# A change to a kernel

A Trainium2 kernel in raw Bass. Each change is traced through the code before it is run; then its result is given, and at the end why.

## The inputs

From the reference program:

~~~python
D_MODEL = 1024
BATCH = 1
SEQ = 512
DEPTH = 1
HEAD_DIM = 64
D_MIX = D_MODEL
N_FOX = (3 * D_MIX // 8) // HEAD_DIM
N_MOBA = (3 * D_MIX // 8) // HEAD_DIM
D_FOX = N_FOX * HEAD_DIM
D_MOBA = N_MOBA * HEAD_DIM
D_LRU = D_MIX - D_FOX - D_MOBA
LRU_GROUP = HEAD_DIM
N_LRU_GROUPS = D_LRU // LRU_GROUP
N_OUT_HEADS = D_MIX // HEAD_DIM
Q_BLOCK = 128
MOBA_BLOCK = 256
MOBA_TOPK = 3
MOBA_Q_CHUNK = 64
CONV_WIDTH = 4
LRU_C = 8.0
D_FF = -(-8 * D_MODEL // (3 * 256)) * 256
ALPHA = (2 * DEPTH) ** 0.25
BETA = (8 * DEPTH) ** -0.25
LN_EPS = 1e-5
RMS_EPS = 1e-6
NEG = -1e30
IN_SIZES = [D_FOX, D_FOX, D_FOX, N_FOX,
            D_MOBA, D_MOBA, D_MOBA,
            D_LRU, D_LRU]
N_IN = sum(IN_SIZES)
IN_SPLITS = [int(s) for s in np.cumsum(IN_SIZES)[:-1]]
kernel_name = "hymba_fox_moba_rglru_deepnorm"
~~~

The reference program's inputs, by name, type and shape:

~~~text
x: float32 [1, 512, 1024]
w_in: float32 [1, 1024, 2822]
b_fgate: float32 [1, 6]
conv_w: float32 [1, 4, 256]
conv_b: float32 [1, 256]
w_rgate: float32 [1, 4, 64, 64]
b_rgate: float32 [1, 256]
w_igate: float32 [1, 4, 64, 64]
b_igate: float32 [1, 256]
lru_lambda: float32 [1, 256]
out_norm_g: float32 [1, 1024]
w_out: float32 [1, 1024, 1024]
ln1_g: float32 [1, 1024]
ln1_b: float32 [1, 1024]
w_ffn_gate: float32 [1, 1024, 2816]
w_ffn_up: float32 [1, 1024, 2816]
w_ffn_down: float32 [1, 2816, 1024]
ln2_g: float32 [1, 1024]
ln2_b: float32 [1, 1024]
~~~

## The kernel

This version passes the check below. Parts that the changes do not touch are left out, as marked.

~~~python
import math
from contextlib import ExitStack
import concourse.bass as bass
from concourse import mybir
def hymba_layer(nc, x, w_in, b_fgate, conv_w, conv_b, w_rgate, b_rgate, w_igate, b_igate, lru_lambda,
                out_norm_g, w_out, ln1_g, ln1_b, w_ffn_gate, w_ffn_up, w_ffn_down, ln2_g, ln2_b, out):
    F32 = mybir.dt.float32
    F32R = mybir.dt.float32r
    ALU = mybir.AluOpType
    ACT = mybir.ActivationFunctionType
    P = 128
    _, S, D = x.shape
    DC = D // P
    ST = S // P
    NFOX = b_fgate.shape[1]
    DH = w_rgate.shape[2]
    DLRU = conv_b.shape[1]
    DFOX = NFOX * DH
    DMOBA = D - DLRU - DFOX
    F = w_ffn_gate.shape[2]
    FT = F // P
    CW = conv_w.shape[1]
    H2 = S
    PAIRS = (DFOX + DMOBA) // P
    FOXP = DFOX // P
    MOBAP = DMOBA // P
    LT = DLRU // P
    YT = D // P
    ALPHA = 2 ** 0.25
    SCALE = 1.0 / math.sqrt(DH)
    BIG = 1e30
    LRU_C = 8.0
    LN_EPS = 1e-5
    RMS_EPS = 1e-6
    BN = 512
    C_FQ, C_FK, C_FV, C_FF = 0, DFOX, 2 * DFOX, 3 * DFOX
    C_MQ = C_FF + NFOX
    C_MK = C_MQ + DMOBA
    C_MV = C_MK + DMOBA
    C_LX = C_MV + DMOBA
    C_LG = C_LX + DLRU
    U_FF = 2 * LT
    U_QKV = U_FF + 1
    U_OUT = U_QKV + 3 * PAIRS
    U_FFN = U_OUT + YT
    U_DOWN = U_FFN + 2 * FT
    SLOTS = 4
# ... lines 48 to 54 left out
    NORMS = YT
# ... lines 56 to 59 left out
    def sb(stack, name, shape, dt=F32):
        return stack.enter_context(nc.sbuf_tensor(name, shape, dt))
    def sem(name):
        return ctx.enter_context(nc.semaphore(name))
# ... lines 64 to 69 left out
    gb = sb(common, "gb", [P, 2, D])
    ident = sb(common, "ident", [P, P])
# ... lines 72 to 76 left out
    q_hi = sb(mix, "q_hi", [P, 2, S], F32R)
    q_lo = sb(mix, "q_lo", [P, 2, S], F32R)
    k_hi = sb(mix, "k_hi", [P, 2, S], F32R)
    k_lo = sb(mix, "k_lo", [P, 2, S], F32R)
# ... lines 81 to 86 left out
    yn = sb(mix, "yn", [P, YT, S])
    mask = sb(mix, "mask", [P, S])
    blockmean = sb(mix, "blockmean", [P, P])
    gate_w = sb(mix, "gate_w", [P, 2 * LT, P])
    par_rows = sb(mix, "par_rows", [P, P])
    par = sb(mix, "par", [P, 32])
    lam = sb(mix, "lam", [P, 8, LT])
    fox_q = sb(mix, "fox_q", [P, 2, S], F32R)
    fox_g = sb(mix, "fox_g", [P, S], F32R)
    fox_k = sb(mix, "fox_k", [P, S], F32R)
    onehot = sb(mix, "onehot", [P, NFOX])
    bf = sb(mix, "bf", [NFOX, 1])
# ... lines 99 to 101 left out
    lru = ExitStack()
    xb = sb(lru, "xb", [P, LT, CW - 1 + S])
    ri = sb(lru, "ri", [P, 2, LT, S])
    xc = sb(lru, "xc", [P, LT, S])
    a_t = sb(lru, "a_t", [P, LT, S])
    th = sb(lru, "th", [P, LT, S])
    lg = sb(lru, "lg", [P, LT, S])
    lru.close()
    att = ExitStack()
    PT_STRIDE = S - P
    PT_COLS = (ST - 1) * PT_STRIDE + S
# ... lines 113 to 122 left out
    silu = sb(ffn, "silu", [P, 2, S])
    z = sb(ffn, "z", [P, 2, D])
    ffn.close()
    fg = yn[0:NFOX, 2:YT, :]
    psum = ctx.enter_context(nc.psum_tensor("psum", [P, 8, H2], F32))
    B_SCORE, B_TRANS, B_OUT = 2, 4, 6
    x_in = [sem(f"x_in{g}") for g in range(ST)]
    raw_in = [sem(f"raw_in{i}") for i in range(SLOTS)]
    par_in = sem("par_in")
    gate_in = sem("gate_in")
    gb_in = sem("gb_in")
    pad_made = sem("pad_made")
    ident_made = sem("ident_made")
    consts_made = sem("consts_made")
    pool_step = sem("pool_step")
    x_tr = sem("x_tr")
    x_hi_done = sem("x_hi_done")
    x_lo_done = sem("x_lo_done")
# ... lines 141 to 143 left out
    par_tr = sem("par_tr")
    par_done = sem("par_done")
# ... lines 146 to 151 left out
    logexp_done = sem("logexp_done")
    log_decay_done = sem("log_decay_done")
    ff_read = sem("ff_read")
    fox_ready = sem("fox_ready")
    fox_q_done = sem("fox_q_done")
    lru_done = sem("lru_done")
    sq_done = sem("sq_done")
# ... lines 159 to 161 left out
    q_hi_done = sem("q_hi_done")
    k_hi_done = sem("k_hi_done")
    q_lo_done = sem("q_lo_done")
    k_lo_done = sem("k_lo_done")
# ... lines 166 to 169 left out
    scores = sem("scores")
# ... lines 171 to 191 left out
    root_arg = sem("root_arg")
    root_done = sem("root_done")
# ... lines 194 to 206 left out
    def f32(ap):
        return ap.bitcast(F32)
    def unit(u):
        return u % SLOTS
    def score_no(p, i, h):
        return (p * ST + i) * 2 + h + 1
    def by_key(buf, h, i):
        row = buf[:, h, i * P:(i + 1) * P]
        return bass.AP(row.tensor, row.offset, [row.ap[0], [PT_STRIDE, i + 1], [1, P]])
    def blocks(bank, n):
        return psum[:, bank, 0:n * P].rearrange("p (j c) -> p j c", c=P)
    def heads(part):
        return vv[:, :, :, part * DH:(part + 1) * DH]
    def v_blocks():
        return psum[:, B_TRANS, :].rearrange("p (t h c) -> p t h c", t=ST, h=2)
    def wait_y(eng, n):
        if n < LT:
            eng.wait_ge(lru_done, n + 1)
        else:
            eng.wait_ge(half_added, 2 * (n - LT) + 2)
    R_CONV, R_CONVB, R_BR = 0, CW * LT, (CW + 1) * LT
    R_BI, R_LAM, R_G = R_BR + LT, R_BR + 2 * LT, R_BR + 3 * LT
    NPAR = R_G + YT
    PAR_DMAS = 7
    DOWN_TURNS = (FT - 6) // 4
    ATANH = [1.0 / (2 * n + 1) for n in range(1, 9)]
    block = ctx.enter_context(nc.Block())
    @block.sync
    def _(sp):
        def load(u, dst, src):
            if u >= SLOTS:
                sp.wait_ge(w_lo_done, u - SLOTS + 1)
            sp.dma_start(dst, src).then_inc(raw_in[unit(u)], 16)
        def by_chunk(u):
            return raw[:, unit(u), :].rearrange("p (c n) -> p c n", c=DC)
        W = D // ST
        for g in range(ST):
            sp.dma_start(x_nat[:, :, g * W:(g + 1) * W], x_v[:, :, g * W:(g + 1) * W]).then_inc(x_in[g], 16)
            if g == 0:
                load(0, by_chunk(0), w_in_v[:, :, proj_col[0]:proj_col[0] + P])
        for u in range(1, U_OUT):
            load(u, by_chunk(u), w_in_v[:, :, proj_col[u]:proj_col[u] + P])
        for n, m in enumerate(out_tiles):
            load(U_OUT + n, raw[:, unit(U_OUT + n), :], w_out[0, m * P:(m + 1) * P, :])
        with sp.Fori(0, FT // 2) as it:
            for k in range(4):
                u = U_FFN + k
                sp.wait_ge(w_lo_done, it * 4 + (u - SLOTS + 1))
                sp.dma_start(by_chunk(u), (gate_v, up_v)[k % 2][:, :, bass.ds(it * (2 * P) + (k // 2) * P, P)])\
                  .then_inc(raw_in[unit(u)], 16)
        for i, v in enumerate((ln2_g, ln2_b)):
            sp.wait_ge(x1_done, ST)
            sp.dma_start(gb[:, i, :], v[0].partition_broadcast(P)).then_inc(gb_in, 16)
        for f in range(FT):
            load(U_DOWN + f, raw[:, unit(U_DOWN + f), :], w_ffn_down[0, f * P:(f + 1) * P, :])
        for s in range(ST):
            sp.wait_ge(out_ready, s + 1)
            sp.dma_start(out_v[:, s, :], z[:, s % 2, :]).then_inc(out_stored[s % 2], 16)
        for b in range(2):
            sp.wait_ge(out_stored[b], 16 * (ST // 2))
    @block.gpsimd
    def _(pool):
        steps = [0]
        def settle(ins):
            steps[0] += 1
            ins.then_inc(pool_step, 1)
            pool.wait_ge(pool_step, steps[0])
        settle(nc.gpsimd.memset(ident[:, :], 0.0))
        nc.gpsimd.affine_select(out=ident[:, :], in_=ident[:, :], compare_op=ALU.not_equal, fill=1.0, base=0,
                                pattern=[[-1, P]], channel_multiplier=1).then_inc(ident_made, 1)
        settle(nc.gpsimd.memset(gate_w[:, :, :], 0.0))
        for g, w in enumerate((w_rgate, w_igate)):
            for t in range(LT):
                for b in range(2):
                    pool.dma_start(gate_w[b * DH:(b + 1) * DH, g * LT + t, b * DH:(b + 1) * DH],
                                   w[0, 2 * t + b, :, :]).then_inc(gate_in, 16)
        nc.gpsimd.memset(xb[:, :, 0:CW - 1], 0.0).then_inc(pad_made, 1)
        settle(nc.gpsimd.memset(eps[:, 0:1], RMS_EPS))
        settle(nc.gpsimd.memset(eps[:, 1:2], LN_EPS))
# ... lines 286 to 289 left out
        settle(nc.gpsimd.affine_select(out=mask[:, S - P:S], in_=mask[:, S - P:S], compare_op=ALU.is_ge, fill=BIG,
                                       base=0, pattern=[[-1, P]], channel_multiplier=1))
# ... lines 292 to 297 left out
        for b, (buf, v) in enumerate(((fox_g, 1.0), (fox_g, 1.0), (fox_k, -1.0), (fox_k, -1.0))):
            ins = nc.gpsimd.memset(f32(buf[32 * b:32 * b + NFOX, :]), v)
            if b < 3:
                settle(ins)
        ins.then_inc(consts_made, 1)
        pool.wait_ge(fox_ready, 4)
        for p in range(MOBAP, PAIRS):
            pool.wait_ge(scores, score_no(p - 1, ST - 1, 1))
            for h in range(2):
                head = 2 * (p - MOBAP) + h
# ... lines 308 to 310 left out
    def _(act):
        for src, r, n in ((conv_w[0].rearrange("j (t p) -> (j t) p", p=P), R_CONV, CW * LT),
# ... lines 313 to 316 left out
                          (out_norm_g[0].rearrange("(t p) -> t p", p=P), R_G, YT)):
            act.dma_start(par_rows[r:r + n, :], src).then_inc(par_in, 16)
        act.dma_start(bf[:, :], b_fgate[0].rearrange("(h a) -> h a", a=1)).then_inc(par_in, 16)
        def split_w(u, turn=0):
            act.wait_ge(raw_in[unit(u)], turn * 16 + 16 * (u // SLOTS + 1))
            if u >= SLOTS:
                act.wait_ge(unit_used, turn * 4 + (u - SLOTS + 1))
            nc.scalar.activation(w_hi[:, unit(u), :], raw[:, unit(u), :], ACT.Copy).then_inc(w_hi_done, 1)
        for c in range(DC):
            if c == 4:
                split_w(0)
            act.wait_ge(x_tr, c + 1)
            nc.scalar.activation(a_hi[:, c, :], psum[:, 2 + c % 6, :], ACT.Copy).then_inc(x_hi_done, 1)
        split_w(1)
        for i, v in enumerate((ln1_g, ln1_b)):
            act.dma_start(gb[:, i, :], v[0].partition_broadcast(P)).then_inc(gb_in, 16)
        for t in range(LT):
            split_w(t + 2)
            act.wait_ge(unit_used, t + 1)
            nc.scalar.activation(xb[:, t, CW - 1:], psum[:, t % 2, :], ACT.Copy).then_inc(xb_done, 1)
        for t in range(LT):
            split_w(LT + t + 2)
            act.wait_ge(unit_used, LT + t + 1)
            nc.scalar.activation(lg[:, t, :], psum[:, (LT + t) % 2, :], ACT.Gelu_apprx_tanh).then_inc(gelu_done, 1)
        act.wait_ge(gates_mm, 1)
        act.wait_ge(par_done, 1)
        for g in range(2):
            for t in range(LT):
                b = (R_BR, R_BI)[g] + t
                nc.scalar.activation(ri[:, g, t, :], psum[:, 2 + g * LT + t, :], ACT.Sigmoid,
                                     bias=par[:, b:b + 1]).then_inc(gates_done, 1)
        split_w(U_FF + 2)
        nc.scalar.activation(lam[:, 0, :], par[:, R_LAM:R_LAM + LT], ACT.Abs).then_inc(logexp_done, 1)
        act.wait_ge(logexp_done, 1)
        nc.scalar.activation(lam[:, 1, :], lam[:, 0, :], ACT.Exp, scale=-1.0).then_inc(logexp_done, 1)
        act.wait_ge(unit_used, U_FF + 1)
        act.wait_ge(par_in, 16 * PAR_DMAS)
        nc.scalar.activation(fg[:, 0, :], psum[0:NFOX, U_FF % 2, :], ACT.Abs, bias=bf[:, 0:1]).then_inc(logexp_done, 1)
        act.wait_ge(logexp_done, 3)
        nc.scalar.activation(fg[:, 1, :], fg[:, 0, :], ACT.Exp, scale=-1.0).then_inc(logexp_done, 1)
        split_w(U_QKV + 2)
        act.wait_ge(log_decay_done, 2)
        act.wait_ge(gates_done, LT)
        for t in range(LT):
            nc.scalar.activation(a_t[:, t, :], ri[:, 0, t, :], ACT.Exp, scale=lam[:, 6, t:t + 1]).then_inc(decay_done, 1)
            nc.scalar.activation(th[:, t, :], ri[:, 0, t, :], ACT.Tanh, scale=lam[:, 7, t:t + 1]).then_inc(decay_done, 1)
        act.wait_ge(root_arg, 1)
        nc.scalar.activation(th[:, :, :], th[:, :, :], ACT.Sqrt).then_inc(root_done, 1)
        nc.scalar.preload_act_table_set("natural_log_exp_and_others")
        def q_high(p, u):
            act.wait_ge(unit_used, u + 1)
            nc.scalar.activation(q_hi[:, p % 2, :], psum[:, u % 2, :], ACT.Copy, scale=-SCALE).then_inc(q_hi_done, 1)
        def k_high(p, u):
            act.wait_ge(unit_used, u + 1)
            nc.scalar.activation(k_hi[:, p % 2, :], psum[:, u % 2, :], ACT.Copy).then_inc(k_hi_done, 1)
        def v_copy(p, u):
            act.wait_ge(unit_used, u + 1)
            if p >= 1:
                act.wait_ge(v_tr, p)
            nc.scalar.activation(vT[:, :], psum[:, u % 2, :], ACT.Copy).then_inc(vT_done, 1)
        def square(n):
            wait_y(act, n)
            if n >= 1:
                act.wait_ge(ms_mm, n)
            nc.scalar.activation(sq[:, :], yraw[:, n % 2, :], ACT.Square).then_inc(sq_done, 1)
        def rms(n):
            act.wait_ge(ms_mm, n + 1)
            if n >= 1:
                act.wait_ge(yn_done, n)
            nc.scalar.activation(rstd[:, :], psum[:, B_OUT, :], ACT.Ln, bias=eps[:, 0:1]).then_inc(ms_read, 1)
            act.wait_ge(ms_read, n + 1)
            nc.scalar.activation(rstd[:, :], rstd[:, :], ACT.Exp, scale=-0.5).then_inc(rstd_done, 1)
        def rstd_rows(n, s):
            k = n * ST + s
            act.wait_ge(var_done, k + 1)
            r = rstd_ln[:, s % 2:s % 2 + 1]
            nc.scalar.activation(r, mv[:, s % 2, 1:2], ACT.Ln, bias=eps[:, 1:2]).then_inc(var_log, 1)
            act.wait_ge(var_log, k + 1)
            nc.scalar.activation(r, r, ACT.Exp, scale=-0.5).then_inc(rstd_ln_done, 1)
        def y_high(n):
            act.wait_ge(yn_done, n + 1)
            act.wait_ge(unit_used, U_OUT)
            nc.scalar.activation(a_hi[:, n, :], yn[:, n, :], ACT.Copy).then_inc(y_hi_done, 1)
        def exponentials(p, i):
            for h in range(2):
                n = score_no(p, i, h)
                act.wait_ge(masked, n)
                if n > 4:
                    act.wait_ge(p_tr, n - 4)
                nc.scalar.activation(prob[:, i % 2, h, 0:(i + 1) * P], smask[:, h, 0:(i + 1) * P], ACT.Exp, scale=-1.0,
                                     bias=nmax[:, h:h + 1], accum_out=rsum[:, h:h + 1]).then_inc(exps, 1)
        def transposed_hi(p, i):
            for h in range(2):
                act.wait_ge(p_tr, score_no(p, i, h))
                if i == 0 and p >= 1:
                    act.wait_ge(pv_done, 2 * (p - 1) + h + 1)
                nc.scalar.activation(by_key(pt_hi, h, i), blocks(B_TRANS + h, i + 1), ACT.Copy).then_inc(pt_hi_done, 1)
        def attend(p, u):
            more = p + 1 < PAIRS
            if not more:
                y_high(0)
            act.wait_ge(v_tr, p + 1)
            if p >= 1:
                act.wait_ge(pv_done, 2 * p)
            nc.scalar.activation(heads(0), v_blocks(), ACT.Copy).then_inc(v_hi_done, 1)
            exponentials(p, 0)
            split_w(u + 2)
            exponentials(p, 1)
            if not more:
                y_high(1)
            transposed_hi(p, 0)
            square(p + 1)
            if more:
                q_high(p + 1, u)
            else:
                y_high(2)
            exponentials(p, 2)
            transposed_hi(p, 1)
            rms(p + 1)
            split_w(u + 3)
            exponentials(p, 3)
            transposed_hi(p, 2)
            if more:
                k_high(p + 1, u + 1)
                split_w(u + 4)
            else:
                y_high(3)
            transposed_hi(p, 3)
            if more:
                v_copy(p + 1, u + 2)
            for h in range(2):
                act.wait_ge(pv_done, 2 * p + h + 1)
                if 2 * p + h >= 1:
                    act.wait_ge(half_added, 2 * p + h)
                nc.scalar.activation(otmp[:, :], psum[DH:P, B_OUT + h, :], ACT.Copy).then_inc(o_copied, 1)
        act.wait_ge(consts_made, 1)
        q_high(0, U_QKV)
        split_w(U_QKV + 3)
        square(0)
        k_high(0, U_QKV + 1)
        rms(0)
        split_w(U_QKV + 4)
        v_copy(0, U_QKV + 2)
        for p in range(PAIRS):
# ... lines 461 to 468 left out
        def x1_high(s):
            act.wait_ge(x1_tr, s + 1)
            nc.scalar.activation(a_hi[:, :, s * P:(s + 1) * P],
                                 psum[:, 2 * s:2 * s + 2, :].rearrange("p b (c n) -> p (b c) n", n=P),
                                 ACT.Copy).then_inc(x1_hi_done, 1)
# ... lines 474 to 482 left out
        def ffn_turn(it):
            for f in range(2):
                for k in range(2):
                    split_w(U_FFN + 2 + 2 * f + k, it)
                act.wait_ge(unit_used, it * 4 + (U_FFN + 2 * f + 1))
                if it is not first:
                    act.wait_ge(hid_done, it * 2 + (f - 1))
                nc.scalar.activation(silu[:, f, :], psum[:, 2 * f, :], ACT.Silu).then_inc(silu_done, 1)
# ... lines 491 to 494 left out
        def split_h(f, turn=0):
            if f >= SLOTS:
                act.wait_ge(unit_used, turn * 4 + (U_DOWN + f - SLOTS + 1))
            act.wait_ge(hid_done, turn * 4 + (f + 1))
            nc.scalar.activation(h_hi[:, f % SLOTS, :], hid[:, bass.ds(turn * (4 * S) + f * S, S)], ACT.Copy)\
              .then_inc(h_hi_done, 1)
# ... lines 501 to 516 left out
    def _(dve):
        steps = [0]
        def step(ins):
            steps[0] += 1
            ins.then_inc(dve_step, 1)
        def settled():
            dve.wait_ge(dve_step, steps[0])
        def split_w(u, turn=0):
            dve.wait_ge(w_hi_done, turn * 4 + (u + 1))
            nc.vector.tensor_tensor(w_lo[:, unit(u), :], raw[:, unit(u), :], f32(w_hi[:, unit(u), :]), ALU.subtract)\
              .then_inc(w_lo_done, 1)
        def log_sigmoid(t):
            step(nc.vector.tensor_scalar(t(3), t(1), 2.0, None, ALU.add))
            settled()
            step(nc.vector.reciprocal(t(4), t(3)))
            settled()
            step(nc.vector.tensor_tensor(t(3), t(1), t(4), ALU.mult))
            settled()
            step(nc.vector.tensor_tensor(t(4), t(3), t(3), ALU.mult))
            settled()
            step(nc.vector.tensor_scalar(t(5), t(4), ATANH[-1], None, ALU.mult))
            for c in reversed(ATANH[:-1]):
                settled()
                step(nc.vector.scalar_tensor_tensor(t(5), t(5), c, t(4), ALU.add, ALU.mult))
            settled()
            step(nc.vector.scalar_tensor_tensor(t(5), t(5), 1.0, t(3), ALU.add, ALU.mult))
            settled()
            step(nc.vector.scalar_tensor_tensor(t(0), t(5), -2.0, t(2), ALU.mult, ALU.add))
            settled()
        dve.wait_ge(par_tr, 1)
        nc.vector.tensor_copy(par[:, 0:NPAR], psum[:, 1, 0:NPAR]).then_inc(par_done, 1)
        for c in range(DC):
            if c == 4:
                split_w(0)
            dve.wait_ge(x_hi_done, c + 1)
            nc.vector.tensor_tensor(a_lo[:, c, :], psum[:, 2 + c % 6, :], f32(a_hi[:, c, :]), ALU.subtract)\
              .then_inc(x_lo_done, 1)
        split_w(1)
        dve.wait_ge(par_done, 1)
        for t in range(LT):
            split_w(t + 2)
            dve.wait_ge(xb_done, t + 1)
            dve.wait_ge(pad_made, 1)
            def tap(j):
                n = R_CONV + j * LT + t
                return xb[:, t, j:j + S], par[:, n:n + 1]
# ... lines 563 to 573 left out
        split_w(LT + 4)
        dve.wait_ge(logexp_done, 2)
        step(nc.vector.tensor_scalar(lam[:, 2, :], par[:, R_LAM:R_LAM + LT], 0.0, None, ALU.min))
        log_sigmoid(lambda k: lam[:, k, :])
        for k, sign in ((6, 1.0), (7, -1.0)):
            nc.vector.tensor_scalar(lam[:, k, :], lam[:, 0, :], sign * LRU_C, None, ALU.mult).then_inc(log_decay_done, 1)
        dve.wait_ge(logexp_done, 4)
        nc.vector.tensor_scalar(fg[:, 2, :], psum[0:NFOX, U_FF % 2, :], bf[:, 0:1], 0.0, ALU.add, ALU.min)\
          .then_inc(ff_read, 1)
        split_w(U_QKV + 2)
        dve.wait_ge(decay_done, 2 * LT)
        dve.wait_ge(gates_done, 2 * LT)
        sq_a = xb[:, :, 0:S]
        step(nc.vector.tensor_tensor(sq_a, a_t[:, :, :], a_t[:, :, :], ALU.mult))
        settled()
        step(nc.vector.scalar_tensor_tensor(th[:, :, :], sq_a, 1.0, th[:, :, :], ALU.add, ALU.mult))
        settled()
        nc.vector.tensor_scalar(th[:, :, :], th[:, :, :], 1e-32, None, ALU.max).then_inc(root_arg, 1)
        step(nc.vector.tensor_tensor(xc[:, :, :], ri[:, 1, :, :], xc[:, :, :], ALU.mult))
        settled()
        dve.wait_ge(root_done, 1)
        step(nc.vector.tensor_tensor(th[:, :, :], th[:, :, :], xc[:, :, :], ALU.mult))
        settled()
        for t in range(LT):
            step(nc.vector.tensor_tensor_scan(xb[:, t, 0:S], a_t[:, t, :], th[:, t, :], 0.0, ALU.mult, ALU.add))
        dve.wait_ge(gelu_done, LT)
        settled()
        for t in range(LT):
            nc.vector.tensor_tensor(yraw[:, t, :], xb[:, t, 0:S], lg[:, t, :], ALU.mult).then_inc(lru_done, 1)
        def forget_bias():
            dve.wait_ge(ff_read, 1)
            log_sigmoid(lambda k: fg[:, k, :])
            dve.wait_ge(consts_made, 1)
            step(nc.vector.tensor_tensor_scan(fg[:, 1, :], f32(fox_g[0:NFOX, :]), fg[:, 0, :], 0.0, ALU.mult, ALU.add))
            settled()
            nc.vector.tensor_copy(fox_k[0:NFOX, :], fg[:, 1, :]).then_inc(fox_ready, 1)
            nc.vector.tensor_copy(fox_g[64:64 + NFOX, :], fg[:, 1, :]).then_inc(fox_ready, 1)
            dve.wait_ge(fox_ready, 2)
            f_hi = f32(fox_k[0:NFOX, :])
            nc.vector.tensor_tensor(fox_k[32:32 + NFOX, :], fg[:, 1, :], f_hi, ALU.subtract).then_inc(fox_ready, 1)
            nc.vector.tensor_tensor(fox_g[96:96 + NFOX, :], fg[:, 1, :], f_hi, ALU.subtract).then_inc(fox_ready, 1)
        def q_low(p, u):
            dve.wait_ge(q_hi_done, p + 1)
            nc.vector.scalar_tensor_tensor(q_lo[:, p % 2, :], psum[:, u % 2, :], -SCALE, f32(q_hi[:, p % 2, :]),
                                           ALU.mult, ALU.subtract).then_inc(q_lo_done, 1)
        def k_low(p, u):
            dve.wait_ge(k_hi_done, p + 1)
            nc.vector.tensor_tensor(k_lo[:, p % 2, :], psum[:, u % 2, :], f32(k_hi[:, p % 2, :]), ALU.subtract)\
              .then_inc(k_lo_done, 1)
        def norm(n):
            dve.wait_ge(rstd_done, n + 1)
            g = R_G + y_tile[n]
            nc.vector.scalar_tensor_tensor(yn[:, n, :], yraw[:, n % 2, :], par[:, g:g + 1], rstd[:, :],
                                           ALU.mult, ALU.mult).then_inc(yn_done, 1)
        def y_low(n):
            dve.wait_ge(y_hi_done, n + 1)
            nc.vector.tensor_tensor(a_lo[:, n, :], yn[:, n, :], f32(a_hi[:, n, :]), ALU.subtract).then_inc(y_lo_done, 1)
        def mask_scores(p, i):
            w = (i + 1) * P
            for h in range(2):
                n = score_no(p, i, h)
                dve.wait_ge(scores, n)
                if n > 2:
                    dve.wait_ge(exps, n - 2)
                nc.vector.tensor_tensor_reduce(out=smask[:, h, 0:w], in0=psum[:, B_SCORE + h, 0:w], in1=mask[:, S - w:S],
                                               scale=1.0, scalar=BIG, op0=ALU.add, op1=ALU.min,
                                               accum_out=nmax[:, h:h + 1]).then_inc(masked, 1)
        def normalise(p, i):
            for h in range(2):
                dve.wait_ge(exps, score_no(p, i, h))
                step(nc.vector.reciprocal(rinv[:, h:h + 1], rsum[:, h:h + 1]))
            for h in range(2):
                settled()
                row = prob[:, i % 2, h, 0:(i + 1) * P]
                nc.vector.tensor_scalar(row, row, rinv[:, h:h + 1], None, ALU.mult).then_inc(probs, 1)
        def transposed_lo(p, i):
            for h in range(2):
                dve.wait_ge(pt_hi_done, score_no(p, i, h))
                nc.vector.tensor_tensor(by_key(pt_lo, h, i), blocks(B_TRANS + h, i + 1), f32(by_key(pt_hi, h, i)),
                                        ALU.subtract).then_inc(pt_lo_done, 1)
        def attend(p, u):
            more = p + 1 < PAIRS
            if not more:
                y_low(0)
            mask_scores(p, 0)
            dve.wait_ge(v_hi_done, p + 1)
            nc.vector.tensor_tensor(heads(1), v_blocks(), f32(heads(0)), ALU.subtract).then_inc(v_lo_done, 1)
            normalise(p, 0)
            mask_scores(p, 1)
            split_w(u + 2)
            normalise(p, 1)
            transposed_lo(p, 0)
            if not more:
                y_low(1)
            mask_scores(p, 2)
            if more:
                q_low(p + 1, u)
            else:
                y_low(2)
            transposed_lo(p, 1)
            normalise(p, 2)
            mask_scores(p, 3)
            norm(p + 1)
            split_w(u + 3)
            normalise(p, 3)
            transposed_lo(p, 2)
            if more:
                k_low(p + 1, u + 1)
                split_w(u + 4)
            else:
                y_low(3)
            transposed_lo(p, 3)
            for h in range(2):
                dve.wait_ge(o_copied, 2 * p + h + 1)
                nc.vector.tensor_tensor(yraw[h * DH:(h + 1) * DH, (p + LT) % 2, :], psum[0:DH, B_OUT + h, :],
                                        otmp[:, :], ALU.add).then_inc(half_added, 1)
        forget_bias()
        q_low(0, U_QKV)
        split_w(U_QKV + 3)
        norm(0)
        k_low(0, U_QKV + 1)
        split_w(U_QKV + 4)
        for p in range(PAIRS):
            attend(p, U_QKV + 3 * (p + 1))
        for n in range(LT + 2, NORMS - 1):
            y_low(n)
        norm(NORMS - 1)
        y_low(NORMS - 1)
        for n in range(SLOTS, YT):
            split_w(U_OUT + n)
        def layer_norm(n, s, dst, done):
            zs, m = z[:, s % 2, :], mv[:, s % 2, :]
            step(nc.vector.scalar_tensor_tensor(zs.rearrange("p (b n) -> p b n", b=2), x_nat[:, s, :].rearrange("p (b n) -> p b n", b=2),
# ... lines 707 to 717 left out
            settled()
            nc.vector.tensor_tensor(dst, zs, gb[:, 1, :], ALU.add).then_inc(done, 1)
        def x1_low(s):
            dve.wait_ge(x1_hi_done, s + 1)
            cols = a_hi[:, :, s * P:(s + 1) * P]
            nc.vector.tensor_tensor(a_lo[:, :, s * P:(s + 1) * P],
                                    psum[:, 2 * s:2 * s + 2, :].rearrange("p b (c n) -> p (b c) n", n=P),
                                    f32(cols), ALU.subtract).then_inc(x1_lo_done, 1)
# ... lines 726 to 738 left out
        def ffn_turn(it):
            for f in range(2):
                for k in range(2):
                    split_w(U_FFN + 2 + 2 * f + k, it)
                dve.wait_ge(silu_done, it * 2 + (f + 1))
                dve.wait_ge(unit_used, it * 4 + (U_FFN + 2 * f + 2))
                nc.vector.tensor_tensor(hid[:, bass.ds(it * (2 * S) + f * S, S)], psum[:, 2 * f + 1, :], silu[:, f, :],
                                        ALU.mult).then_inc(hid_done, 1)
# ... lines 747 to 749 left out
        def split_h(f, turn=0):
            dve.wait_ge(h_hi_done, turn * 4 + (f + 1))
            nc.vector.tensor_tensor(h_lo[:, f % SLOTS, :], hid[:, bass.ds(turn * (4 * S) + f * S, S)],
                                    f32(h_hi[:, f % SLOTS, :]), ALU.subtract).then_inc(h_lo_done, 1)
# ... lines 754 to 762 left out
        for f in range(FT - 2, FT):
            split_w(U_DOWN + f)
            split_h(f)
        dve.wait_ge(gb_in, 64)
        for s in range(ST):
            dve.wait_ge(rows_down, s + 1)
# ... lines 769 to 772 left out
    def _(pe):
        def three(dst, s_hi, s_lo, m_hi, m_lo, start, stop):
            nc.tensor.matmul(dst, s_hi, m_hi, start=start, stop=False)
            nc.tensor.matmul(dst, s_hi, m_lo, start=False, stop=False)
            return nc.tensor.matmul(dst, s_lo, m_hi, start=False, stop=stop)
        def unit_ready(u, turn=0):
            pe.wait_ge(w_lo_done, turn * 4 + (u + 1))
        def chunk(dst, u, c):
            cols = slice(c * P, (c + 1) * P)
            return three(dst, w_hi[:, unit(u), cols], w_lo[:, unit(u), cols], a_hi[:, c, :], a_lo[:, c, :],
                         c == 0, c == DC - 1)
        def bank_free(u):
            v = u - 2
            if v < 0:
                if u == 1:
                    pe.wait_ge(par_done, 1)
            elif v < LT:
                pe.wait_ge(xb_done, v + 1)
            elif v < 2 * LT:
                pe.wait_ge(gelu_done, v - LT + 1)
            elif v == U_FF:
                pe.wait_ge(ff_read, 1)
            else:
                p, k = divmod(v - U_QKV, 3)
                pe.wait_ge((q_lo_done, k_lo_done, vT_done)[k], p + 1)
        def project(u, quarter):
            if quarter == 0:
                unit_ready(u)
                bank_free(u)
            for c in range(2 * quarter, 2 * quarter + 2):
                if u == 0:
                    pe.wait_ge(x_lo_done, c + 1)
                last = chunk(psum[:, u % 2, :], u, c)
            if quarter == 3:
                last.then_inc(unit_used, 1)
        def gates():
            pe.wait_ge(conv_done, LT)
            pe.wait_ge(gate_in, 16 * 4 * LT)
            for g in range(2):
                for t in range(LT):
                    last = nc.tensor.matmul(psum[:, 2 + g * LT + t, :], gate_w[:, g * LT + t, :], xc[:, t, :],
                                            start=True, stop=True)
            last.then_inc(gates_mm, 1)
        def mean_square(n):
            pe.wait_ge(sq_done, n + 1)
            if n >= 1:
                pe.wait_ge(ms_read, n)
            nc.tensor.matmul(psum[:, B_OUT, :], blockmean[:, :], sq[:, :], start=True, stop=True).then_inc(ms_mm, 1)
        def transpose_v(p):
            pe.wait_ge(vT_done, p + 1)
            if p >= 1:
                pe.wait_ge(pt_lo_done, score_no(p - 1, ST - 1, 0))
            for t in range(ST):
                last = nc.tensor.transpose(psum[:, B_TRANS, t * P:(t + 1) * P], vT[:, t * P:(t + 1) * P], ident[:, :])
            last.then_inc(v_tr, 1)
        def score(p, i):
            w = (i + 1) * P
            if i == 0:
                pe.wait_ge(q_lo_done, p + 1)
                pe.wait_ge(k_lo_done, p + 1)
            for h in range(2):
                n = score_no(p, i, h)
                if n > 2:
                    pe.wait_ge(masked, n - 2)
                dst = psum[:, B_SCORE + h, 0:w]
                rows = slice(h * DH, (h + 1) * DH)
                cols = slice(i * P, (i + 1) * P)
                fox = p >= MOBAP
                if fox:
                    pe.wait_ge(fox_q_done, 2 * (p - MOBAP) + h + 1)
                    nc.tensor.matmul(dst, fox_q[:, h, cols], fox_k[:, 0:w], start=True, stop=False)
                b = p % 2
                three(dst, q_hi[rows, b, cols], q_lo[rows, b, cols], k_hi[rows, b, 0:w], k_lo[rows, b, 0:w],
                      not fox, True).then_inc(scores, 1)
        def transpose_p(p, i):
            for h in range(2):
                n = score_no(p, i, h)
                pe.wait_ge(probs, n)
                if n > 2:
                    pe.wait_ge(pt_lo_done, n - 2)
                if i == 0 and h == 0:
                    pe.wait_ge(v_lo_done, p + 1)
                for j in range(i + 1):
                    last = nc.tensor.transpose(psum[:, B_TRANS + h, j * P:(j + 1) * P],
                                               prob[:, i % 2, h, j * P:(j + 1) * P], ident[:, :])
                last.then_inc(p_tr, 1)
        def values(p, h):
            pe.wait_ge(pt_lo_done, score_no(p, ST - 1, h))
            pe.wait_ge(ms_read, p + 2)
            if p >= 1:
                pe.wait_ge(half_added, 2 * (p - 1) + h + 1)
            for j in range(ST):
                cols = slice(j * PT_STRIDE + j * P, j * PT_STRIDE + S)
                for buf in (pt_hi, pt_lo):
                    last = nc.tensor.matmul(psum[:, B_OUT + h, j * P:S], vv[:, j, h, :], buf[:, h, cols],
                                            start=(j == 0 and buf is pt_hi), stop=(j == ST - 1 and buf is pt_lo))
            last.then_inc(pv_done, 1)
        def rows_times(s, a_parts, w_slot, first, last_one, only=None):
            hi, lo = (a[:, s * P:(s + 1) * P] for a in a_parts)
            steps = [(hi, w_hi, 0), (hi, w_hi, 1), (hi, w_lo, 0), (hi, w_lo, 1), (lo, w_hi, 0), (lo, w_hi, 1)]
            for k in (only if only is not None else range(6)):
                a, w, half = steps[k]
                last = nc.tensor.matmul(psum[:, 2 * s + half, :], a, w[:, w_slot, half * S:(half + 1) * S],
                                        start=first and k < 2, stop=last_one and k >= 4)
            return last
        def mix_rows(s, n, only=None):
            if s == 0 or n >= SLOTS:
                unit_ready(U_OUT + n)
                pe.wait_ge(y_lo_done, n + 1)
            return rows_times(s, (a_hi[:, n, :], a_lo[:, n, :]), unit(U_OUT + n), n == 0, n == YT - 1, only)
        def attend(p, beside):
            take = iter(beside)
            def piece(n=1):
                for _ in range(n):
                    next(take)()
            piece()
            transpose_v(p)
            score(p, 0)
            piece()
            score(p, 1)
            piece()
            transpose_p(p, 0)
            piece()
            score(p, 2)
            piece()
            transpose_p(p, 1)
            mean_square(p + 1)
            piece()
            score(p, 3)
            transpose_p(p, 2)
            piece(3)
            transpose_p(p, 3)
            piece()
            values(p, 0)
            piece()
            values(p, 1)
            piece()
        pe.wait_ge(ident_made, 1)
        pe.wait_ge(par_in, 16 * PAR_DMAS)
        nc.tensor.transpose(psum[:, 1, 0:NPAR], par_rows[0:NPAR, :], ident[0:NPAR, 0:NPAR]).then_inc(par_tr, 1)
        for c in range(DC):
            pe.wait_ge(x_in[c * ST // DC], 16)
            if c >= 6:
                pe.wait_ge(x_lo_done, c - 5)
            for t in range(ST):
                last = nc.tensor.transpose(psum[:, 2 + c % 6, t * P:(t + 1) * P], x_nat[:, t, c * P:(c + 1) * P],
                                           ident[:, :])
            last.then_inc(x_tr, 1)
        for u in range(U_FF):
            for quarter in range(4):
                project(u, quarter)
            if u == U_FF - 2:
                gates()
        for u in range(U_FF, U_QKV + 3):
            for quarter in range(4):
                project(u, quarter)
            if u == U_QKV + 1:
                mean_square(0)
        pe.wait_ge(gates_done, 2 * LT)
        for p in range(PAIRS):
            u = U_QKV + 3 * (p + 1)
# ... lines 934 to 948 left out
        def transpose_x1(s):
            pe.wait_ge(x1_done, s + 1)
            for c in range(DC):
                last = nc.tensor.transpose(psum[:, 2 * s + c // 4, (c % 4) * P:(c % 4 + 1) * P],
                                           x_nat[:, s, c * P:(c + 1) * P], ident[:, :])
            last.then_inc(x1_tr, 1)
# ... lines 955 to 965 left out
        def ffn_turn(it):
            for k in range(4):
                unit_ready(U_FFN + k, it)
                if it is not first:
                    pe.wait_ge((silu_done, hid_done)[k % 2], it * 2 + (k // 2 - 1))
                for c in range(DC):
                    last = chunk(psum[:, k, :], U_FFN + k, c)
                last.then_inc(unit_used, 1)
# ... lines 974 to 979 left out
        def down(f, s, turn=0):
            return rows_times(s, (h_hi[:, f % SLOTS, :], h_lo[:, f % SLOTS, :]), unit(U_DOWN + f),
                              f == 0, f == FT - 1)
        def down_ready(f, turn=0):
            unit_ready(U_DOWN + f, turn)
            pe.wait_ge(h_lo_done, turn * 4 + (f + 1))
# ... lines 986 to 1003 left out
_INS = ['x', 'w_in', 'b_fgate', 'conv_w', 'conv_b', 'w_rgate', 'b_rgate', 'w_igate', 'b_igate', 'lru_lambda',
        'out_norm_g', 'w_out', 'ln1_g', 'ln1_b', 'w_ffn_gate', 'w_ffn_up', 'w_ffn_down', 'ln2_g', 'ln2_b']
def kernel(**inputs):
# ... lines 1007 to 1011 left out
    for name in _INS:
        a = np.ascontiguousarray(inputs[name])
        arrays[f"in_{name}_dram"] = a
        args.append(nc.dram_tensor(f"in_{name}_dram", a.shape, mybir.dt.from_np(a.dtype), kind="ExternalInput").ap())
    shape = np.shape(inputs['x'])
    args.append(nc.dram_tensor("out_0_dram", shape, mybir.dt.float32, kind="ExternalOutput").ap())
# ... lines 1018 to 1021 left out
~~~

## The check

Each version is built for the chip and then run in the instruction-level simulator with its race detector on. The run must end, and the outputs must be finite and agree with the reference within bounds. A version can fail by a data race, a semaphore race, a deadlock, NaN or inf, wrong values, a read of memory that it has not written, or a refusal by the build. The simulator fills memory that was never written with NaN and refuses most reads of bytes that still belong to an earlier tile. The race detector takes semaphore waits and drains, with what follows from them, as order. Queue order serves between TensorE's matmuls and transposes, except in the row-tile case below; on another engine it does not order a compute instruction's write after an earlier compute instruction's read, whatever the distance. It also counts as data races, when nothing orders them, two engines on one PSUM bank and 32-partition quadrant, reads included; two matmuls from different row tiles of one tiling mode into one bank and quadrant; and two Pool instructions in which different Q7 cores both read or both write the same 16 partitions, the cores being counted from each operand's start partition. A wait on an engine's compute instruction covers its earlier compute instructions. Most reads of SBUF or PSUM bytes last written under another tensor's name are refused, padding included.

## Change 1, to the kernel above

~~~diff
--- before.py
+++ after.py
@@ -105,7 +105,6 @@
     xc = sb(lru, "xc", [P, LT, S])
     a_t = sb(lru, "a_t", [P, LT, S])
     th = sb(lru, "th", [P, LT, S])
-    lg = sb(lru, "lg", [P, LT, S])
     lru.close()
     att = ExitStack()
     PT_STRIDE = S - P
@@ -123,7 +122,9 @@
     silu = sb(ffn, "silu", [P, 2, S])
     z = sb(ffn, "z", [P, 2, D])
     ffn.close()
-    fg = yn[0:NFOX, 2:YT, :]
+    lg = yn[:, YT - 2 - LT:YT - 2, :]
+    def fg(k):
+        return gb[0:NFOX, k // 2, k % 2 * S:(k % 2 + 1) * S] if k < 4 else yn[0:NFOX, YT + 2 - k, :]
     psum = ctx.enter_context(nc.psum_tensor("psum", [P, 8, H2], F32))
     B_SCORE, B_TRANS, B_OUT = 2, 4, 6
     x_in = [sem(f"x_in{g}") for g in range(ST)]
@@ -152,6 +153,8 @@
     logexp_done = sem("logexp_done")
     log_decay_done = sem("log_decay_done")
     ff_read = sem("ff_read")
+    forget_log = sem("forget_log")
+    forget_sum = sem("forget_sum")
     fox_ready = sem("fox_ready")
     fox_q_done = sem("fox_q_done")
     lru_done = sem("lru_done")
@@ -246,6 +249,9 @@
                 load(0, by_chunk(0), w_in_v[:, :, proj_col[0]:proj_col[0] + P])
         for u in range(1, U_OUT):
             load(u, by_chunk(u), w_in_v[:, :, proj_col[u]:proj_col[u] + P])
+        sp.wait_ge(fox_ready, 4)
+        for i, v in enumerate((ln1_g, ln1_b)):
+            sp.dma_start(gb[:, i, :], v[0].partition_broadcast(P)).then_inc(gb_in, 16)
         for n, m in enumerate(out_tiles):
             load(U_OUT + n, raw[:, unit(U_OUT + n), :], w_out[0, m * P:(m + 1) * P, :])
         with sp.Fori(0, FT // 2) as it:
@@ -300,6 +306,30 @@
             if b < 3:
                 settle(ins)
         ins.then_inc(consts_made, 1)
+        def add_times(dst, a, c, b):
+            settle(nc.gpsimd.tensor_scalar(fg(0), a, c, None, ALU.add))
+            settle(nc.gpsimd.tensor_tensor(dst, fg(0), b, ALU.mult))
+        pool.wait_ge(logexp_done, 4)
+        pool.wait_ge(ff_read, 1)
+        settle(nc.gpsimd.tensor_scalar(fg(3), fg(1), 8.0 / 49, -24.0 / 49, ALU.mult, ALU.add))
+        for _ in range(3):
+            add_times(fg(4), fg(1), 2.0, fg(3))
+            add_times(fg(3), fg(4), 2.0, fg(3))
+        settle(nc.gpsimd.tensor_tensor(fg(3), fg(1), fg(3), ALU.mult))
+        settle(nc.gpsimd.tensor_tensor(fg(4), fg(3), fg(3), ALU.mult))
+        settle(nc.gpsimd.tensor_scalar(fg(5), fg(4), ATANH[-1], None, ALU.mult))
+        for c in reversed(ATANH[:-1]):
+            add_times(fg(5), fg(5), c, fg(4))
+        add_times(fg(5), fg(5), 1.0, fg(3))
+        settle(nc.gpsimd.tensor_scalar(fg(5), fg(5), 2.0, None, ALU.mult))
+        nc.gpsimd.tensor_tensor(fg(0), fg(5), fg(2), ALU.add).then_inc(forget_log, 1)
+        pool.wait_ge(forget_sum, 1)
+        f_hi = f32(fox_k[0:NFOX, :])
+        nc.gpsimd.tensor_copy(fox_k[0:NFOX, :], fg(1)).then_inc(fox_ready, 1)
+        nc.gpsimd.tensor_copy(fox_g[64:64 + NFOX, :], fg(1)).then_inc(fox_ready, 1)
+        pool.wait_ge(fox_ready, 2)
+        nc.gpsimd.tensor_tensor(fox_k[32:32 + NFOX, :], fg(1), f_hi, ALU.subtract).then_inc(fox_ready, 1)
+        nc.gpsimd.tensor_tensor(fox_g[96:96 + NFOX, :], fg(1), f_hi, ALU.subtract).then_inc(fox_ready, 1)
         pool.wait_ge(fox_ready, 4)
         for p in range(MOBAP, PAIRS):
             pool.wait_ge(scores, score_no(p - 1, ST - 1, 1))
@@ -323,13 +353,11 @@
                 act.wait_ge(unit_used, turn * 4 + (u - SLOTS + 1))
             nc.scalar.activation(w_hi[:, unit(u), :], raw[:, unit(u), :], ACT.Copy).then_inc(w_hi_done, 1)
         for c in range(DC):
-            if c == 4:
+            if c == 2:
                 split_w(0)
             act.wait_ge(x_tr, c + 1)
             nc.scalar.activation(a_hi[:, c, :], psum[:, 2 + c % 6, :], ACT.Copy).then_inc(x_hi_done, 1)
         split_w(1)
-        for i, v in enumerate((ln1_g, ln1_b)):
-            act.dma_start(gb[:, i, :], v[0].partition_broadcast(P)).then_inc(gb_in, 16)
         for t in range(LT):
             split_w(t + 2)
             act.wait_ge(unit_used, t + 1)
@@ -351,18 +379,15 @@
         nc.scalar.activation(lam[:, 1, :], lam[:, 0, :], ACT.Exp, scale=-1.0).then_inc(logexp_done, 1)
         act.wait_ge(unit_used, U_FF + 1)
         act.wait_ge(par_in, 16 * PAR_DMAS)
-        nc.scalar.activation(fg[:, 0, :], psum[0:NFOX, U_FF % 2, :], ACT.Abs, bias=bf[:, 0:1]).then_inc(logexp_done, 1)
+        nc.scalar.activation(fg(0), psum[0:NFOX, U_FF % 2, :], ACT.Abs, bias=bf[:, 0:1]).then_inc(logexp_done, 1)
         act.wait_ge(logexp_done, 3)
-        nc.scalar.activation(fg[:, 1, :], fg[:, 0, :], ACT.Exp, scale=-1.0).then_inc(logexp_done, 1)
+        nc.scalar.activation(fg(1), fg(0), ACT.Exp, scale=-1.0).then_inc(logexp_done, 1)
         split_w(U_QKV + 2)
         act.wait_ge(log_decay_done, 2)
         act.wait_ge(gates_done, LT)
         for t in range(LT):
             nc.scalar.activation(a_t[:, t, :], ri[:, 0, t, :], ACT.Exp, scale=lam[:, 6, t:t + 1]).then_inc(decay_done, 1)
             nc.scalar.activation(th[:, t, :], ri[:, 0, t, :], ACT.Tanh, scale=lam[:, 7, t:t + 1]).then_inc(decay_done, 1)
-        act.wait_ge(root_arg, 1)
-        nc.scalar.activation(th[:, :, :], th[:, :, :], ACT.Sqrt).then_inc(root_done, 1)
-        nc.scalar.preload_act_table_set("natural_log_exp_and_others")
         def q_high(p, u):
             act.wait_ge(unit_used, u + 1)
             nc.scalar.activation(q_hi[:, p % 2, :], psum[:, u % 2, :], ACT.Copy, scale=-SCALE).then_inc(q_hi_done, 1)
@@ -425,6 +450,10 @@
             if not more:
                 y_high(1)
             transposed_hi(p, 0)
+            if p == 0:
+                square(0)
+                act.wait_ge(consts_made, 1)
+                rms(0)
             square(p + 1)
             if more:
                 q_high(p + 1, u)
@@ -449,12 +478,12 @@
                 if 2 * p + h >= 1:
                     act.wait_ge(half_added, 2 * p + h)
                 nc.scalar.activation(otmp[:, :], psum[DH:P, B_OUT + h, :], ACT.Copy).then_inc(o_copied, 1)
-        act.wait_ge(consts_made, 1)
         q_high(0, U_QKV)
+        act.wait_ge(root_arg, 1)
+        nc.scalar.activation(th[:, :, :], th[:, :, :], ACT.Sqrt).then_inc(root_done, 1)
         split_w(U_QKV + 3)
-        square(0)
+        nc.scalar.preload_act_table_set("natural_log_exp_and_others")
         k_high(0, U_QKV + 1)
-        rms(0)
         split_w(U_QKV + 4)
         v_copy(0, U_QKV + 2)
         for p in range(PAIRS):
@@ -543,15 +572,23 @@
             settled()
             step(nc.vector.scalar_tensor_tensor(t(0), t(5), -2.0, t(2), ALU.mult, ALU.add))
             settled()
-        dve.wait_ge(par_tr, 1)
-        nc.vector.tensor_copy(par[:, 0:NPAR], psum[:, 1, 0:NPAR]).then_inc(par_done, 1)
+        def q_low(p, u):
+            dve.wait_ge(q_hi_done, p + 1)
+            nc.vector.scalar_tensor_tensor(q_lo[:, p % 2, :], psum[:, u % 2, :], -SCALE, f32(q_hi[:, p % 2, :]),
+                                           ALU.mult, ALU.subtract).then_inc(q_lo_done, 1)
+        def k_low(p, u):
+            dve.wait_ge(k_hi_done, p + 1)
+            nc.vector.tensor_tensor(k_lo[:, p % 2, :], psum[:, u % 2, :], f32(k_hi[:, p % 2, :]), ALU.subtract)\
+              .then_inc(k_lo_done, 1)
         for c in range(DC):
-            if c == 4:
+            if c == 2:
                 split_w(0)
             dve.wait_ge(x_hi_done, c + 1)
             nc.vector.tensor_tensor(a_lo[:, c, :], psum[:, 2 + c % 6, :], f32(a_hi[:, c, :]), ALU.subtract)\
               .then_inc(x_lo_done, 1)
         split_w(1)
+        dve.wait_ge(par_tr, 1)
+        nc.vector.tensor_copy(par[:, 0:NPAR], psum[:, 7, 0:NPAR]).then_inc(par_done, 1)
         dve.wait_ge(par_done, 1)
         for t in range(LT):
             split_w(t + 2)
@@ -578,9 +615,10 @@
         for k, sign in ((6, 1.0), (7, -1.0)):
             nc.vector.tensor_scalar(lam[:, k, :], lam[:, 0, :], sign * LRU_C, None, ALU.mult).then_inc(log_decay_done, 1)
         dve.wait_ge(logexp_done, 4)
-        nc.vector.tensor_scalar(fg[:, 2, :], psum[0:NFOX, U_FF % 2, :], bf[:, 0:1], 0.0, ALU.add, ALU.min)\
+        nc.vector.tensor_scalar(fg(2), psum[0:NFOX, U_FF % 2, :], bf[:, 0:1], 0.0, ALU.add, ALU.min)\
           .then_inc(ff_read, 1)
         split_w(U_QKV + 2)
+        q_low(0, U_QKV)
         dve.wait_ge(decay_done, 2 * LT)
         dve.wait_ge(gates_done, 2 * LT)
         sq_a = xb[:, :, 0:S]
@@ -589,8 +627,10 @@
         step(nc.vector.scalar_tensor_tensor(th[:, :, :], sq_a, 1.0, th[:, :, :], ALU.add, ALU.mult))
         settled()
         nc.vector.tensor_scalar(th[:, :, :], th[:, :, :], 1e-32, None, ALU.max).then_inc(root_arg, 1)
+        split_w(U_QKV + 3)
         step(nc.vector.tensor_tensor(xc[:, :, :], ri[:, 1, :, :], xc[:, :, :], ALU.mult))
         settled()
+        k_low(0, U_QKV + 1)
         dve.wait_ge(root_done, 1)
         step(nc.vector.tensor_tensor(th[:, :, :], th[:, :, :], xc[:, :, :], ALU.mult))
         settled()
@@ -600,26 +640,6 @@
         settled()
         for t in range(LT):
             nc.vector.tensor_tensor(yraw[:, t, :], xb[:, t, 0:S], lg[:, t, :], ALU.mult).then_inc(lru_done, 1)
-        def forget_bias():
-            dve.wait_ge(ff_read, 1)
-            log_sigmoid(lambda k: fg[:, k, :])
-            dve.wait_ge(consts_made, 1)
-            step(nc.vector.tensor_tensor_scan(fg[:, 1, :], f32(fox_g[0:NFOX, :]), fg[:, 0, :], 0.0, ALU.mult, ALU.add))
-            settled()
-            nc.vector.tensor_copy(fox_k[0:NFOX, :], fg[:, 1, :]).then_inc(fox_ready, 1)
-            nc.vector.tensor_copy(fox_g[64:64 + NFOX, :], fg[:, 1, :]).then_inc(fox_ready, 1)
-            dve.wait_ge(fox_ready, 2)
-            f_hi = f32(fox_k[0:NFOX, :])
-            nc.vector.tensor_tensor(fox_k[32:32 + NFOX, :], fg[:, 1, :], f_hi, ALU.subtract).then_inc(fox_ready, 1)
-            nc.vector.tensor_tensor(fox_g[96:96 + NFOX, :], fg[:, 1, :], f_hi, ALU.subtract).then_inc(fox_ready, 1)
-        def q_low(p, u):
-            dve.wait_ge(q_hi_done, p + 1)
-            nc.vector.scalar_tensor_tensor(q_lo[:, p % 2, :], psum[:, u % 2, :], -SCALE, f32(q_hi[:, p % 2, :]),
-                                           ALU.mult, ALU.subtract).then_inc(q_lo_done, 1)
-        def k_low(p, u):
-            dve.wait_ge(k_hi_done, p + 1)
-            nc.vector.tensor_tensor(k_lo[:, p % 2, :], psum[:, u % 2, :], f32(k_hi[:, p % 2, :]), ALU.subtract)\
-              .then_inc(k_lo_done, 1)
         def norm(n):
             dve.wait_ge(rstd_done, n + 1)
             g = R_G + y_tile[n]
@@ -663,6 +683,13 @@
             split_w(u + 2)
             normalise(p, 1)
             transposed_lo(p, 0)
+            if p == 0:
+                norm(0)
+            if p == 1:
+                dve.wait_ge(forget_log, 1)
+                dve.wait_ge(consts_made, 1)
+                nc.vector.tensor_tensor_scan(fg(1), f32(fox_g[0:NFOX, :]), fg(0), 0.0, ALU.mult, ALU.add)\
+                  .then_inc(forget_sum, 1)
             if not more:
                 y_low(1)
             mask_scores(p, 2)
@@ -687,11 +714,6 @@
                 dve.wait_ge(o_copied, 2 * p + h + 1)
                 nc.vector.tensor_tensor(yraw[h * DH:(h + 1) * DH, (p + LT) % 2, :], psum[0:DH, B_OUT + h, :],
                                         otmp[:, :], ALU.add).then_inc(half_added, 1)
-        forget_bias()
-        q_low(0, U_QKV)
-        split_w(U_QKV + 3)
-        norm(0)
-        k_low(0, U_QKV + 1)
         split_w(U_QKV + 4)
         for p in range(PAIRS):
             attend(p, U_QKV + 3 * (p + 1))
@@ -783,16 +805,13 @@
                          c == 0, c == DC - 1)
         def bank_free(u):
             v = u - 2
-            if v < 0:
-                if u == 1:
-                    pe.wait_ge(par_done, 1)
-            elif v < LT:
+            if 0 <= v < LT:
                 pe.wait_ge(xb_done, v + 1)
-            elif v < 2 * LT:
+            elif LT <= v < 2 * LT:
                 pe.wait_ge(gelu_done, v - LT + 1)
             elif v == U_FF:
                 pe.wait_ge(ff_read, 1)
-            else:
+            elif v > U_FF:
                 p, k = divmod(v - U_QKV, 3)
                 pe.wait_ge((q_lo_done, k_lo_done, vT_done)[k], p + 1)
         def project(u, quarter):
@@ -893,6 +912,8 @@
             piece()
             transpose_p(p, 0)
             piece()
+            if p == 0:
+                mean_square(0)
             score(p, 2)
             piece()
             transpose_p(p, 1)
@@ -908,8 +929,6 @@
             values(p, 1)
             piece()
         pe.wait_ge(ident_made, 1)
-        pe.wait_ge(par_in, 16 * PAR_DMAS)
-        nc.tensor.transpose(psum[:, 1, 0:NPAR], par_rows[0:NPAR, :], ident[0:NPAR, 0:NPAR]).then_inc(par_tr, 1)
         for c in range(DC):
             pe.wait_ge(x_in[c * ST // DC], 16)
             if c >= 6:
@@ -921,13 +940,15 @@
         for u in range(U_FF):
             for quarter in range(4):
                 project(u, quarter)
+            if u == 0:
+                pe.wait_ge(par_in, 16 * PAR_DMAS)
+                pe.wait_ge(x_lo_done, DC)
+                nc.tensor.transpose(psum[:, 7, 0:NPAR], par_rows[0:NPAR, :], ident[0:NPAR, 0:NPAR]).then_inc(par_tr, 1)
             if u == U_FF - 2:
                 gates()
         for u in range(U_FF, U_QKV + 3):
             for quarter in range(4):
                 project(u, quarter)
-            if u == U_QKV + 1:
-                mean_square(0)
         pe.wait_ge(gates_done, 2 * LT)
         for p in range(PAIRS):
             u = U_QKV + 3 * (p + 1)
~~~

### Trace

1. Hunks in order.
   - `lg` leaves the `lru` stack and becomes `yn[:, YT-2-LT:YT-2, :]`. `fg` becomes a function over `gb` and `yn`.
   - New semaphores `forget_log` and `forget_sum`.
   - SP: the `gb` loads of ln1 move here, behind `fox_ready >= 4`.
   - Pool: gets the log-sigmoid chain on `fg(0..5)` and the four `fox_k`/`fox_g` writes.
   - ACT: `split_w(0)` at c == 2, `gb` DMAs gone, `fg` calls, Sqrt after `q_high(0)`, `square(0)`/`rms(0)` inside `attend(0)`.
   - DVE: `par` copy from bank 7 after the x splits, `q_low(0)`, `split_w(8)` and `k_low(0)` earlier, `forget_bias` gone, `norm(0)` in `attend(0)`, the scan in `attend(1)`.
   - PE: `bank_free` rewritten, `par` transpose to bank 7 after unit 0, `mean_square(0)` in `attend(0)`.

2. Constants: S=512, DC=8, ST=4, NFOX=6, LT=2, YT=8, PAIRS=6, MOBAP=3, U_FF=4, U_QKV=5, U_OUT=23. The new views are:
   - `lg` = `yn[:, 4:6, :]`, so `lg[:, 0]` is yn row 4 and `lg[:, 1]` is yn row 5, all 128 partitions.
   - `fg(0)`, `fg(1)` = `gb[0:6, 0, 0:512]` and `gb[0:6, 0, 512:1024]`. `fg(2)`, `fg(3)` are the same halves of `gb[0:6, 1]`.
   - `fg(4)` = `yn[0:6, 8+2-4]` = row 6. `fg(5)` = `yn[0:6, 8+2-5]` = row 5.
   Row 5 therefore appears in both `fg(5)` and `lg[:, 1]`, on partitions 0 to 5.

3. Do the lifetimes of `lg[:, 1]` and `fg(5)` overlap? ACT writes it with `Gelu_apprx_tanh` into `lg[:, 1, :]`, before its four `logexp_done` increments. Pool starts with `pool.wait_ge(logexp_done, 4)`, and a wait on an engine's compute instruction covers its earlier compute instructions, so the two writes are ordered. The reader is DVE: `nc.vector.tensor_tensor(yraw[:, t, :], xb[:, t, 0:S], lg[:, t, :], ALU.mult).then_inc(lru_done, 1)` at t = 1. It stands after `root_done`, the `th` multiply and both `xb` scans.

4. What orders that read with Pool's `tensor_scalar(fg(5), fg(4), ATANH[-1], ...)`? Pool waits before it only on `logexp_done >= 4`, `ff_read >= 1` and its own `pool_step`. DVE increments `ff_read` at `fg(2)`, before `split_w(7)`, `q_low(0)`, the `th` work and the scans, so this wait does not cover the later `lg` read. Pool waits on neither `lru_done` nor `yn_done` there. In the other direction, DVE's first wait on Pool's chain is `forget_log` in `attend(1)`, long after the `lg` read. No chain joins the two in either direction. After the first write, `add_times(fg(5), ...)` writes row 5 seven times with c from `ATANH[:-1]`, then once with 1.0, then the times-2: all equally unordered. The read at t = 1 can take Pool's series values for partitions 0 to 5 in place of the gelu.

5. Is row 6 (`fg(4)`) clean? `norm(n)` writes `yn[:, n]`; `norm(6)` comes in `attend(5)`, after DVE's `forget_log` wait in `attend(1)`, which covers Pool's last read of `fg(4)`. `norm(4)` and `norm(5)`, in `attend(3)` and `attend(4)`, also follow DVE's own `lg` reads by way of `lru_done`, `square` and the later `rstd_done`. Only the `lg[:, 1]`/`fg(5)` pair remains open.

6. Arithmetic of Pool's chain. With y = `fg(1)` in (0, 1], the seed is (8y-24)/49, about -1/(2+y): times 2+y it gives -0.980 at y=0, -1.020 at 0.5 and -0.980 at 1. Each trip does r = ((y+2)r + 2)r, which squares the error, so three trips leave 0.02^8. Then `fg(3)` = -y/(2+y), the series carries the negative sign, and 2 times it plus `fg(2)` is log-sigmoid. The formula is right. All operands are SBUF on partitions 0 to 5, one Q7 core, and each intermediate has a `settle`.

7. `gb` reuse: SP's loads wait `fox_ready >= 4`. The last two increments are Pool's subtractions, readers of `fg(1)`, and everything before them on Pool and, through `forget_sum`, the scan on DVE is covered. SP reaches this wait having issued loads up to unit 22. That load needs `w_lo_done >= 19`, supplied in `attend(2)` (units 16, 17, 18), while `fox_ready` fills from `attend(1)`. No cycle forms.

8. Start-up order. ACT: decays, `q_high(0)`, then `root_arg`. DVE: `q_low(0)` needs `q_hi_done >= 1`, which precedes ACT's wait for `root_arg`; `root_arg` follows; then `split_w(8)` needs ACT's Sqrt and split, both free to run. `k_low(0)` needs `k_hi_done`, from unit 6, whose bank needs `ff_read`. PE unit 7 needs `q_lo_done >= 1`, already given. This progresses.

9. Bank 7: PE waits `x_lo_done >= 8` before the `par` transpose, so c = 5's readers are done. `gates()` uses banks 2 to 5. `bank_free(1)` loses `par_done`, but bank 1 no longer holds `par`, so that removed wait guards nothing.

10. `mean_square(0)` precedes `mean_square(1)`. ACT does `square(0)`, `rms(0)`, `square(1)` with `ms_mm >= 1`, and DVE's `norm(0)` waits `rstd_done >= 1`; the later `rms(1)` waits `yn_done >= 1`. PE's wait for `sq_done >= 1` follows `transpose_p(0,0)`, which feeds ACT's `transposed_hi(0,0)` before the square. It closes.

11. Weighing: the build sees in-range views of one tensor, and no deadlock was found in printed lines. Partly left out: kernel; the verdict does not rest on those lines. The overlap of `fg(5)` with `lg[:, 1]` on partitions 0 to 5 of yn row 5 holds on every schedule as an unordered pair of accesses. Wrong values could follow from it, but the detector should meet the pair first. The forecast is a data race between Pool's writes of `fg(5)` and DVE's read of `lg`.

Verdict before the run: it fails with a data race (chance of passing: 4 in 100).

### Result

The version failed with a data race.

~~~text
RaceCondition: Single-core race (core 0)
READ(mask) without proper synchronization with prior op WRITE(mask) which is Pool instruction #23, but this READ is only synchronized with Pool instructions through #17.
Prior Instruction I-236 :  PL Memset wait:S[pool_step]>=7 out=[dt.float32@mask_set:[[512, 128], [1, 512]]] mode=Const constant=0  update:S[pool_step]++1
Current Instruction I-1260 : DVE TENSOR_TENSOR_REDUCE_ADD_MIN wait:S[scores]>=1 out=[dt.float32@smask_set:[[1024, 128], [1, 128]], dt.float32@nmax_set:[[2, 128], [1, 1]]] in=[dt.float32@psum_set+1024:[[4096, 128], [1, 128]], dt.float32@mask_set+384:[[512, 128], [1, 128]], 1000000000000000000000000000000, 1] isa_opcode=174 verify=True op_name=TENSOR_TENSOR_REDUCE_ADD_MIN rd1_en=True subdim=0 shape=CustomDveShape.TTSS imm2=0.0 row=1 perf_max=0 stateful=False 
~~~

## Trying a fix

DVE I-1260, the first `mask_scores(0, 0)`, waits for `scores` >= 1 and reads `mask`; it is ordered only through Pool #17, while I-236, the `mask` memset, is Pool #23. Deleting `forget_bias()` before `attend(0)` took away DVE's `consts_made` wait, now only in `attend(1)`. It must return before the first mask read. There it also reaches `mean_square(0)`, through `masked` and `sq_done`, for `blockmean`, likely made before `consts_made`; ACT's own wait now follows `square(0)`.
The moved `norm(0)` had likewise ordered DVE's `lru_done` reads before `attend(0)`, where a left-out buffer likely reuses `xb` bytes, so that wait is added.
Step 4's separate race also stands: `fg(5)` is yn row 5, inside `lg`'s rows 4 and 5. Index `k + 2` gives rows 6 and 7.

~~~diff
--- before.py
+++ after.py
@@ -125,5 +125,5 @@
     lg = yn[:, YT - 2 - LT:YT - 2, :]
     def fg(k):
-        return gb[0:NFOX, k // 2, k % 2 * S:(k % 2 + 1) * S] if k < 4 else yn[0:NFOX, YT + 2 - k, :]
+        return gb[0:NFOX, k // 2, k % 2 * S:(k % 2 + 1) * S] if k < 4 else yn[0:NFOX, k + 2, :]
     psum = ctx.enter_context(nc.psum_tensor("psum", [P, 8, H2], F32))
     B_SCORE, B_TRANS, B_OUT = 2, 4, 6
@@ -688,5 +688,4 @@
             if p == 1:
                 dve.wait_ge(forget_log, 1)
-                dve.wait_ge(consts_made, 1)
                 nc.vector.tensor_tensor_scan(fg(1), f32(fox_g[0:NFOX, :]), fg(0), 0.0, ALU.mult, ALU.add)\
                   .then_inc(forget_sum, 1)
@@ -716,4 +715,6 @@
                                         otmp[:, :], ALU.add).then_inc(half_added, 1)
         split_w(U_QKV + 4)
+        dve.wait_ge(consts_made, 1)
+        dve.wait_ge(lru_done, LT)
         for p in range(PAIRS):
             attend(p, U_QKV + 3 * (p + 1))
~~~

Every mask read now follows `consts_made`, and ACT inherits it through `masked`. Pool makes the constants before waiting for the forget inputs, and DVE alone produces `lru_done`, so neither wait closes a cycle. Row 7 is next written by `norm(7)`, after the `forget_log` wait. No count or space total changes. The main risk is a left-out buffer reusing LRU bytes, which the first fault may have hidden. Chance of passing: 80 in 100.

The patched version passed the check.

The passing run fits `consts_made` as the missing order; the patched version was not run on a chip. That wait cures the race on `mask`, and `k + 2` separates `fg(5)` from `lg`. `lru_done` may add more order than needed: it guesses at left-out lines. "had likewise ordered DVE's `lru_done` reads" is too wide: `square(0)` waits for `lru_done` >= 1, only the first of two. The deleted `forget_bias()` had ordered both reads before `attend(0)`, through the `settled()` waits on steps that come after them. No hunk was tested alone. The moves of change 1 stay.

## Why change 1 failed

The rule comes from the check: a read of what another engine wrote needs a path of semaphore waits or drains from the write. Pool finishes `mask` before it increments `consts_made`. Before the change, `forget_bias()` ran `dve.wait_ge(consts_made, 1)` ahead of `attend(0)`, and that wait covered every later mask read on DVE. It was not the only path: ACT waited for `consts_made` before `q_high(0)`, and DVE's `q_low(0)` waited for `q_hi_done`. Change 1 also moved ACT's wait behind `square(0)` in `attend(0)`, so both paths to the first mask read were lost.

The Trainium skill calls unsynchronised access by two engines a real hazard, so a chip has no guarantee: a Pool that is late with the mask could give wrong scores.

The trace in hindsight. The outcome was reached by a wrong cause: the message names `mask`, which no step examined. Steps 3 and 4 decided the forecast, on `fg(5)` against `lg[:, 1]`. That pair is unordered in the printed code; the result neither confirms nor refutes it. The patched version lacks it: `k + 2` puts `fg(4)` in row 6 and `fg(5)` in row 7, while `lg` keeps rows 4 and 5.

Step 11 is false where it says "the detector should meet the pair first"; the detector reported the `mask` pair. Step 5's "Only the `lg[:, 1]`/`fg(5)` pair remains open" holds for the rows of `yn` alone. Step 1 listed "`forget_bias` gone" but no step followed its `consts_made` wait, nor ACT's wait for the same semaphore, which the change moved. The recounted figures hold: seed products -0.980, -1.020, -0.980; seven series writes; `w_lo_done >= 19`.

To carry over. When a removed or moved block held a semaphore wait, list every later access that the wait also covered, on that engine and on engines that inherit its order, here DVE's `mask` reads, and find the chain of waits that now orders the first of them.
